# A change to a kernel

A Trainium2 kernel in Tile. Each change is traced through the code before it is run; then its result is given, and at the end why.

## The inputs

From the reference program:

~~~python
D_MODEL = 4096
BATCH = 1
SEQ = 256
DEPTH = 2
N_EVEN = (DEPTH + 1) // 2
N_ODD = DEPTH // 2
EPS = 1e-6
ROPE_THETA = 500000.0
HEAD_DIM = 128
ROT_DIM = HEAD_DIM // 4
S5_WIDTH = D_MODEL // 4
S5_GROUP = 16
S5_GROUPS = S5_WIDTH // S5_GROUP
S5_STATE = 64
DIL_PATTERNS = ((128, 1), (512, 4), (2048, 16))
N_DIL = len(DIL_PATTERNS)
DIL_HEADS = D_MODEL // 512
DIL_WIDTH = DIL_HEADS * HEAD_DIM
EVEN_IN = 2 * S5_WIDTH + 3 * N_DIL * DIL_WIDTH + DIL_WIDTH
EVEN_MIX = S5_WIDTH + DIL_WIDTH
MLA_HEADS = D_MODEL // HEAD_DIM
MLA_NOPE = HEAD_DIM - ROT_DIM
MLA_V = HEAD_DIM
Q_RANK = 1536
KV_RANK = 512
IDX_HEADS = D_MODEL // 128
IDX_DIM = 128
IDX_TOPK_MAX = 256
Q_BLOCK = 128
C_WIDTH = MLA_HEADS * MLA_V
ODD_IN = Q_RANK + KV_RANK + ROT_DIM + IDX_DIM + IDX_HEADS + C_WIDTH
kernel_name = 'hybrid_s5_dilated_dsa_trunk'
~~~

The reference program's inputs, by name, type and shape:

~~~text
x: float32 [1, 256, 4096]
even_norm: float32 [1, 4096]
even_w_in: float32 [1, 4096, 12288]
s5_lambda_re: float32 [1, 64, 64]
s5_lambda_im: float32 [1, 64, 64]
s5_log_step: float32 [1, 64]
s5_b_re: float32 [1, 64, 64, 16]
s5_b_im: float32 [1, 64, 64, 16]
s5_c_re: float32 [1, 64, 16, 64]
s5_c_im: float32 [1, 64, 16, 64]
s5_d: float32 [1, 1024]
s5_glu_w: float32 [1, 1024, 1024]
s5_glu_b: float32 [1, 1024]
even_w_out: float32 [1, 2048, 4096]
odd_norm: float32 [1, 4096]
odd_w_in: float32 [1, 4096, 6336]
mla_q_norm: float32 [1, 1536]
mla_kv_norm: float32 [1, 512]
idx_k_norm: float32 [1, 128]
mla_w_uq: float32 [1, 1536, 4096]
mla_w_uk: float32 [1, 512, 32, 96]
mla_w_uv: float32 [1, 512, 32, 128]
idx_w_q: float32 [1, 1536, 4096]
odd_w_out: float32 [1, 4096, 4096]
final_norm: float32 [4096]
~~~

## The kernel

This version passes the check below. Parts that the changes do not touch are left out, as marked.

~~~python
import math
import numpy as np
import concourse.bass as bass
import concourse.tile as tile
from concourse import mybir
F32 = mybir.dt.float32
F32R = mybir.dt.float32r
I32 = mybir.dt.int32
AF = mybir.ActivationFunctionType
OP = mybir.AluOpType
D = 4096
L = 256
EPS = 1e-6
# ... lines 14 to 16 left out
NPAIR = 32
# ... lines 18 to 39 left out
_f = [('ge', 32), ('go', 32), ('gq', 12), ('gkv', 4), ('lre', 32), ('lim', 32), ('lst', 32),
      ('sd', 8), ('nv', 32), ('rope', 128), ('ropi', 192)]
SP = {}
# ... lines 43 to 46 left out
SPW = _o
def _blocks(n):
    k = -(-n // 512)
    out, o = [], 0
    for i in range(k):
        w = min(-(-n // (k * 16)) * 16, n - o)
        out.append((o, w))
        o += w
    return out
def head_cols(h):
    c = []
    for g in range(3):
        for j in range(2):
            b = 2 * S5W + g * 3 * 1024 + j * 1024 + h * HD
            c.append(np.arange(b, b + HD))
    for g in range(3):
        b = 2 * S5W + g * 3 * 1024 + 2 * 1024 + h * HD
        c.append(np.arange(b, b + HD))
    b = 2 * S5W + 9 * 1024 + h * HD
    c.append(np.arange(b, b + HD))
    return np.concatenate(c)
def column_plan():
# ... lines 69 to 81 left out
    for g in range(8):
# ... lines 83 to 85 left out
        uq.append(np.concatenate(c))
# ... lines 87 to 92 left out
def pack_weight(w, chunks, kper, korder=None):
    kt = w.shape[0] // 128
    korder = korder or list(range(kt))
    w3 = w.reshape(kt, 128, w.shape[1])
    out = []
    for cols in chunks:
        for s in range(0, kt, kper):
            blk = w3[korder[s:s + kper]][:, :, cols]
            out.append(blk.transpose(1, 0, 2).reshape(-1))
    return np.concatenate(out)
def lay_out(inp):
# ... lines 104 to 106 left out
    a['xtok'] = np.ascontiguousarray(x)
    a['xT'] = np.ascontiguousarray(x.T.reshape(8, 4, 128, L).transpose(0, 2, 1, 3).reshape(8, 128, 4 * L))
# ... lines 109 to 116 left out
    a['w_uk'] = pack_weight(f['mla_w_uk'][0].reshape(KVR, -1), plan['uk'], 2)
    a['w_uv'] = pack_weight(f['mla_w_uv'][0].reshape(KVR, -1), plan['uv'], 2)
    a['w_odd_out'] = np.concatenate([pack_weight(f['odd_w_out'][0], plan['odd_out'][:3], 1),
                                     pack_weight(f['odd_w_out'][0], plan['odd_out'][3:], 2)])
    sp = np.zeros((128, SPW), np.float32)
    def put(n, v):
        sp[:, SP[n][0]:SP[n][1]] = v
    put('ge', f['even_norm'][0].reshape(32, 128).T)
    put('go', f['odd_norm'][0].reshape(32, 128).T)
    put('gq', f['mla_q_norm'][0].reshape(12, 128).T)
    put('gkv', f['mla_kv_norm'][0].reshape(4, 128).T)
    def pairs(v):
        return v.reshape(NPAIR, 128).T
# ... lines 130 to 132 left out
    put('sd', f['s5_d'][0].reshape(8, 128).T)
# ... lines 134 to 137 left out
    rope = np.concatenate([c, c, -s, s], 1).reshape(2, 128, 64).transpose(1, 0, 2).reshape(128, 128)
    put('rope', rope)
    r2 = rope.reshape(128, 2, 64)
    put('ropi', np.concatenate([np.concatenate([r2[64:, 0]] * 2), r2[:, 1], r2[:, 1]], 1))
    a['sp'] = sp
    i = np.arange(128)[:, None]
    j = np.arange(128)[None, :]
    mk = np.zeros((128, 3, 256), np.float32)
    for g, dil in enumerate((1, 4, 16)):
        same = (i - j) % dil == 0
# ... lines 148 to 151 left out
        mk[:, g, :128] = np.where(off & same, 0.0, NEG)
        mk[:, g, 128:] = np.where((j <= i) & same, 0.0, NEG)
    a['mk'] = mk.reshape(128, 768)
    a['ident'] = np.eye(128, dtype=np.float32)
    def blockdiag(re, im):
        o = np.zeros((128, NPAIR, 2, 32), np.float32)
        for r, v in enumerate((re, im)):
            v4 = v.reshape(NPAIR, 2, 64, 16)
            for half in range(2):
                o[half * 64:(half + 1) * 64, :, r, half * 16:(half + 1) * 16] = v4[:, half].transpose(1, 0, 2)
# ... lines 162 to 168 stand in the diff
    return {k: np.ascontiguousarray(v) for k, v in a.items()}
SHAPES = {
# ... lines 171 to 177 stand in the diff
    def __init__(self, name, w, off, ks, kper, ncols, act, evac, req=None, begin=None):
        self.name, self.w, self.off, self.ks, self.kper, self.ncols = name, w, off, ks, kper, ncols
# ... lines 180 to 183 left out
class Side:
    def __init__(self):
        self.jobs = []
    def add(self, gen, rate=1.0, first=False):
        j = [gen, rate, 0.0, False]
        self.jobs.insert(0, j) if first else self.jobs.append(j)
        return j
# ... lines 191 to 198 left out
    def advance(self):
        for j in list(self.jobs):
            j[2] += j[1]
            while j[2] >= 1.0 and not j[3]:
                j[2] -= 1.0
                self.step(j)
    def finish(self, j):
        while not j[3]:
# ... lines 207 to 210 left out
def _build(nc, tc, t, debug):
    from contextlib import ExitStack
    ctx = ExitStack()
    with ctx:
        cp = ctx.enter_context(tc.tile_pool(name="const", bufs=1))
        big = ctx.enter_context(tc.tile_pool(name="big", bufs=1))
        st = ctx.enter_context(tc.tile_pool(name="stream", bufs=1))
# ... lines 218 to 220 left out
        V, A, G, T, DMA = nc.vector, nc.scalar, nc.gpsimd, nc.tensor, nc.sync
        banks = [ps.tile([128, 512], F32, name=f"bank{i}") for i in range(8)]
        x2d = dr.tile([L, D], F32, name="x2d") if debug is None or 'x2' not in debug else debug['x2']
        gated = dr.tile([128, 2, D], F32, name="gated") if debug is None or 'gate' not in debug else debug['gate']
# ... lines 225 to 231 left out
        sp = cp.tile([128, SPW], F32, name="sp")
        ident = cp.tile([128, 128], F32, name="ident")
# ... lines 234 to 237 left out
        def spc(n, i=None):
            a, b = SP[n]
            return sp[:, a:b] if i is None else sp[:, a + i:a + i + 1]
        rope = spc('rope').rearrange("p (t c) -> p t c", t=2)
        steps = []
        side = Side()
        def add_chunk(c):
            n = len(c.ks) // c.kper
# ... lines 246 to 257 stand in the diff
                cs = slice(k * wd // parts, (k + 1) * wd // parts)
                DMA.dma_start(r[:, cs], src[:, cs])
            raw[i] = r
        def split(i, parts=1):
            c = steps[i][0]
            wd = c.kper * c.ncols
            r = raw.pop(i)
            if c.defer and steps[i][1] >= len(c.ks) // c.kper - c.defer:
                h = u['f'].tile([128, wd], F32R, name="dh", bufs=c.defer)
                l = u['f'].tile([128, wd], F32R, name="dl", bufs=c.defer)
            else:
                h = st.tile([128, wd], F32R, name="wh", tag="wh", bufs=3)
# ... lines 270 to 277 stand in the diff
                nb = len(c.blocks)
                c.banks = [[banks[main_set[(rot['main'] + q * nb + b) % len(main_set)]] for b in range(nb)]
                           for q in range(2)]
                rot['main'] += 2 * nb
            hls = hl.pop(i)
            n = len(c.ks) // c.kper
            if c.half:
                half_products(c, s, hls)
                return
            if not c.defer or s < n - c.defer:
                for q in range(2):
                    products(c, s, q, hls)
                return
            c.kept = getattr(c, 'kept', []) + [(s, hls)]
            products(c, s, 0, hls)
            if last:
                c.mid(c)
                for s, hls in c.kept:
                    products(c, s, 1, hls)
# ... lines 297 to 304 left out
        def products(c, s, q, hls):
            h, l = hls
            tok = slice(q * 128, (q + 1) * 128)
            n = len(c.ks) // c.kper
            for kk in range(c.kper):
                xh, xl = c.act(c.ks[s * c.kper + kk])
                f0 = s == 0 and kk == 0
                l0 = s == n - 1 and kk == c.kper - 1
                b0 = kk * c.ncols
                for b, (o, n_) in enumerate(c.blocks):
                    acc = c.banks[q][b][:, :n_]
                    T.matmul(acc, xh[:, tok], h[:, b0 + o:b0 + o + n_], start=f0, stop=False)
                    T.matmul(acc, xh[:, tok], l[:, b0 + o:b0 + o + n_], start=False, stop=False)
                for b, (o, n_) in enumerate(c.blocks):
                    acc = c.banks[q][b][:, :n_]
                    T.matmul(acc, xl[:, tok], h[:, b0 + o:b0 + o + n_], start=False, stop=l0)
        def split_to(hi, lo, src, scale=None):
            split_all([(hi, lo, src, scale)])
        def split_all(parts):
            for hi, lo, src, scale in parts:
                if scale is None:
                    A.activation(hi, src, AF.Copy)
                else:
                    A.activation(hi, src, AF.Copy, scale=scale)
            for hi, lo, src, scale in parts:
                if scale is None:
                    V.tensor_tensor(lo, src, hi.bitcast(F32), op=OP.subtract)
                else:
                    V.scalar_tensor_tensor(lo, src, scale, hi.bitcast(F32), op0=OP.mult, op1=OP.subtract)
# ... lines 334 to 348 left out
        def rstd_of(y, sums, n):
            v = tmp2[:, 0, :]
            total(v, sums)
            G.tensor_scalar(v, v, 1.0 / n, EPS, op0=OP.mult, op1=OP.add)
            rsqrt(y, v)
        def factor_of(f, sums, n):
# ... lines 355 to 359 left out
            G.tensor_scalar(v, v, EPS, None, op0=OP.add)
# ... lines 361 to 368 left out
        def scaled(d, src, scale, k):
            if k == 0:
                if scale is None:
                    A.activation(d, src, AF.Copy)
                else:
                    A.activation(d, src, AF.Copy, scale=scale)
            elif scale is None:
                V.tensor_copy(d, src)
            else:
                V.tensor_scalar(d, src, scale, None, op0=OP.mult)
# ... lines 379 to 383 left out
        def rope_tabs(n):
            c = rope[:, :, None, 0:32].to_broadcast([128, 2, n, 32])
            s = rope[:, :, None, 32:64].to_broadcast([128, 2, n, 32])
            return c, s
        ep = ctx.enter_context(ExitStack())
        e = ep.enter_context(tc.tile_pool(name="even", bufs=1))
        xh = big.tile([128, 32, L], F32R, name="xh", tag="xh")
        xl = big.tile([128, 32, L], F32R, name="xl", tag="xl")
# ... lines 392 to 405 stand in the diff
                kt = 4 * i + k
                split_to(xh[:, kt, :], xl[:, kt, :], p[:, k * L:(k + 1) * L], spc('ge', kt))
        def sums_gen():
            xt = t['xtok'].rearrange("(t p) c -> p t c", p=128)
            for _ in range(7):
                yield
            for i in range(4):
                g = e.tile([128, 2, 1024], F32, name="xs", tag="A")
                DMA.dma_start(g, xt[:, :, i * 1024:(i + 1) * 1024])
# ... lines 415 to 419 left out
            rstd_of(rstd, ss[:, :, 0:4], D)
            yield
        s5 = {}
        def tiny(name):
            return e.tile([128, NPAIR], F32, name=name)
        def pexp(out, x, a, b, ki, c):
# ... lines 426 to 441 left out
            yield
            V.tensor_copy(ki, b)
# ... lines 444 to 454 stand in the diff
                w[n] = e.tile([128, 2, 4, 32], F32, name="t_" + n, tag=n)
            na, nb = w['m1'][:, 0], w['m1'][:, 1]
            kk, z = w['m2'][:, 0], w['m2'][:, 1]
            s, c = w['sc'][:, 0], w['sc'][:, 1]
            p8 = slice(b4 * 4, b4 * 4 + 4)
            nv = spc('nv')[:, None, :].to_broadcast([128, 4, 32])
            V.tensor_tensor(na, nv, s5['ta'][:, p8, None].to_broadcast([128, 4, 32]), op=OP.mult)
            V.tensor_tensor(nb, nv, s5['tb'][:, p8, None].to_broadcast([128, 4, 32]), op=OP.mult)
# ... lines 463 to 483 left out
            s5['ab', b4] = ab
            yield
            q8 = e.tile([128, 6, 4], F32, name="q8")
            mag, lr, li = s5['mag'][:, p8], s5['lr'][:, p8], spc('lim')[:, p8]
# ... lines 488 to 501 left out
            V.tensor_tensor(ci, ci, tt, op=OP.subtract)
            V.tensor_tensor(ci, ci, den, op=OP.mult)
            yield
            bp = bps.pop(b4)
            if b4 + 1 < 8:
                bp_dma(b4 + 1)
            bb = e.tile([128, 2, 4, 32], F32, name="bb")
            tm = w['n2'][:, 0]
            crb = cr[:, :, None].to_broadcast([128, 4, 32])
            cib = ci[:, :, None].to_broadcast([128, 4, 32])
            G.tensor_tensor(bb[:, 0], bp[:, :, 0], crb, op=OP.mult)
            G.tensor_tensor(tm, bp[:, :, 1], cib, op=OP.mult)
            G.tensor_tensor(bb[:, 0], bb[:, 0], tm, op=OP.subtract)
            G.tensor_tensor(bb[:, 1], bp[:, :, 1], crb, op=OP.mult)
            G.tensor_tensor(tm, bp[:, :, 0], cib, op=OP.mult)
# ... lines 517 to 519 left out
            s5['bb', b4] = bb
        def s5_operands(b4):
            bb = s5.pop(('bb', b4))
            bk = side_bank()
            for r in range(2):
# ... lines 525 to 538 stand in the diff
            tab = e.tile([128, 2, 16, 16], F32, name="tab", bufs=2)
            n2 = e.tile([128, 2, 16, 16], F32, name="n2", tag="n2")
            a2 = ab[:, :, q, 16:32]
            bc = ab[:, 0, q, 0:16]
            bs = ab[:, 1, q, 0:16]
            G.tensor_tensor(tab, a2[:, :, :, None].to_broadcast([128, 2, 16, 16]),
                            bc[:, None, None, :].to_broadcast([128, 2, 16, 16]), op=OP.mult)
            for r in range(2):
                G.tensor_tensor(n2[:, r], a2[:, 1 - r, :, None].to_broadcast([128, 16, 16]),
                                bs[:, None, :].to_broadcast([128, 16, 16]), op=OP.mult)
            G.tensor_tensor(tab[:, 0], tab[:, 0], n2[:, 0], op=OP.subtract)
            G.tensor_tensor(tab[:, 1], tab[:, 1], n2[:, 1], op=OP.add)
            s5['tab', p] = tab.rearrange("p r a b -> p r (a b)")
        def s5_prep():
            for _ in range(5):
# ... lines 554 to 556 left out
            w5 = e.tile([128, 4, NPAIR], F32, name="w5", tag="sc")
            dt, a, b, cc = (w5[:, k] for k in range(4))
            ki = e.tile([128, NPAIR], I32, name="s5ki", tag="n2")
            s5.update(lr=lr, mag=mag, ta=ta, tb=tb)
            yield from pexp(dt, spc('lst'), a, b, ki, cc)
            G.tensor_scalar(lr, spc('lre'), -1e-4, None, op0=OP.min)
            G.tensor_tensor(ta, lr, dt, op=OP.mult)
            yield from pexp(mag, ta, a, b, ki, cc)
            G.tensor_tensor(ta, spc('lim'), dt, op=OP.mult)
# ... lines 566 to 572 left out
            G.tensor_tensor(tb, ta, a, op=OP.subtract)
# ... lines 574 to 577 left out
        def s5_main(stage):
            for i in range(4):
                bk = side_bank()
                for k in range(2):
                    ct = 2 * i + k
                    for q in range(2):
                        T.transpose(bk[:, k * L + q * 128:k * L + (q + 1) * 128],
                                    stage[:, q, ct * 128:(ct + 1) * 128], ident)
# ... lines 586 to 592 stand in the diff
            for b4 in range(8):
# ... lines 594 to 600 stand in the diff
                        s5_angle_table(p + 1)
                    tab = s5.pop(('tab', p))
                    bk = side_bank()
                    bu = bk.rearrange("p (r c) -> p r c", r=2)
                    for r in range(2):
                        T.matmul(bu[:, r], stk[0:96, 0, j, r * 128:(r + 1) * 128], stk[0:96, 1, j, :], start=True, stop=True)
                    m1 = e.tile([128, 2, L], F32, name="m1", tag="m1")
                    m2 = e.tile([128, 2, L], F32, name="m2", tag="m2")
                    sc = e.tile([128, 2, L], F32, name="sc", tag="sc")
# ... lines 610 to 615 stand in the diff
                    yield
# ... lines 617 to 629 stand in the diff
                else:
                    yield
                bk = side_bank()
# ... lines 633 to 648 stand in the diff
            cur['yl'] = big.tile([128, 8, L], F32R, name="yl", tag="mla")
            for k in range(0, 8, 2):
                split_to(cur['yh'][:, k:k + 2, :], cur['yl'][:, k:k + 2, :], yT[:, k:k + 2, :], 0.5)
                yield
        def even_head(h, stage):
            zs = stage[:, :, 1152:1280]
            mx = e.tile([128, 2, 3], F32, name="mx")
            sm = e.tile([128, 4, 2], F32, name="sm")
            v6 = stage[:, :, 0:768].rearrange("p t (n c) -> p t n c", n=6)[:, :, :, 0:32]
            c6, s6 = rope_tabs(6)
            for q in range(2):
                rr = e.tile([128, 2, 6, 32], F32, name="rr", tag="n2")
                rope_to(G, v6[:, q], rr[:, 0], rr[:, 1], c6[:, q], s6[:, q])
                if q == 0:
# ... lines 663 to 668 stand in the diff
            S = e.tile([128, 3, 384], F32, name="S", tag="SP", bufs=2)
            qk = {}
            def tr(g):
                bk = side_bank()
                for a in range(2):
                    for q in range(2):
                        T.transpose(bk[:, a * L + q * 128:a * L + (q + 1) * 128],
                                    stage[:, q, (2 * g + a) * 128:(2 * g + a + 1) * 128], ident)
                o = e.tile([128, 2, L], F32, name="qkT", bufs=2)
                A.activation(o, bk.rearrange("p (a c) -> p a c", a=2), AF.Copy)
                qk[g] = o
            def score(g):
# ... lines 681 to 684 left out
                V.tensor_tensor_reduce(S[:, g, 0:128], bk[:, 0:128], mk[:, g, 128:256], 1.0, NEG,
                                       OP.add, OP.max, mx[:, 0, g:g + 1])
                V.tensor_tensor_reduce(S[:, g, 128:384], bk[:, 128:384], mk[:, g, :], 1.0, NEG,
# ... lines 688 to 697 left out
            V.tensor_scalar(sm[:, 0], sm[:, 0], -SCALE, None, op0=OP.mult)
            A.activation(S[:, :, 0:128], S[:, :, 0:128], AF.Exp, bias=sm[:, 0, 0:1], scale=SCALE,
# ... lines 700 to 705 stand in the diff
            yield
            PT = e.tile([128, 3, 384], F32, name="PT", tag="SP", bufs=2)
            for g in range(3):
                bk = side_bank()
                for a in range(3):
                    T.transpose(bk[:, a * 128:(a + 1) * 128], S[:, g, a * 128:(a + 1) * 128], ident)
                A.activation(PT[:, g, :], bk[:, :384], AF.Copy)
                yield
            bk = side_bank()
            for g in range(3):
                T.matmul(bk[:, 0:128], PT[:, g, 0:128], stage[:, 0, 768 + g * 128:896 + g * 128],
                         start=(g == 0), stop=(g == 2))
            for g in range(3):
                for a in range(2):
                    T.matmul(bk[:, 128:256], PT[:, g, 128 + a * 128:256 + a * 128],
                             stage[:, a, 768 + g * 128:896 + g * 128],
# ... lines 722 to 728 left out
            for q in range(2):
                T.transpose(bk[:, q * 128:(q + 1) * 128], ob[:, q], ident)
            split_to(mhb[:, h, :], mlb[:, h, :], bk[:, :L])
            yield
        cur = {}
        def act_x(k):
            return xh[:, k, :], xl[:, k, :]
        woff = 0
        def req_u(k):
            while cur['xdone'] < k // 4:
                side.step(cur['x'])
        def x_gen():
            cur['xdone'] = 0
# ... lines 742 to 768 stand in the diff
            def f(c):
                u0 = 8 * i
# ... lines 771 to 781 left out
                for h in range(NH_E):
                    if u0 <= 10 * h + 9 < u0 + 8:
                        half = ring[:, :, 10 * (h % 2):10 * (h % 2) + 10, :].rearrange("p t n c -> p t (n c)")
                        cur['head', h] = side.add(even_head(h, half), 0.56, first=True)
            return f
        for i in range(10):
            add_chunk(Chunk(f'h{i}', 'w_even_in', woff, list(range(32)), 1, 1024, act_x, evac_heads(i)))
            woff += D * 1024
        def evac_z(c):
            side.finish(cur['head', NH_E - 1])
            side.finish(s5['job'])
# ... lines 793 to 805 left out
        def begin_glu():
            gb = e.tile([128, 1024], F32, name="gb", tag="SP", bufs=2)
            DMA.dma_start(gb, t['glub'].to_broadcast([128, 1024]))
            cur['gb'] = gb
        def evac_glu(c):
# ... lines 811 to 813 left out
            for q in range(2):
                for b in range(2):
                    src = c.banks[q][b]
                    tg = ('tab', 'tab', 'm1', 'm2')[2 * q + b]
                    th = e.tile([128, 512], F32, name="gt", tag=tg, bufs=2 if tg == 'tab' else 1)
                    V.tensor_tensor(th, src, gb[:, b * 512:(b + 1) * 512], op=OP.add)
                    A.activation(th, th, AF.Tanh, scale=0.5)
                    ths.append((th, z[:, q, b * 512:(b + 1) * 512]))
            mha = big.tile([128, 8, L], F32R, name="mha", tag="mha")
            mla = big.tile([128, 8, L], F32R, name="mla", tag="mla")
            cur['mha'], cur['mla'] = mha, mla
            cur['adone'] = 0
            def aout():
# ... lines 827 to 831 left out
                for i in range(4):
                    bk = side_bank()
                    for k in range(2):
                        ct = 2 * i + k
                        for q in range(2):
                            T.transpose(bk[:, k * L + q * 128:k * L + (q + 1) * 128],
                                        z[:, q, ct * 128:(ct + 1) * 128], ident)
# ... lines 839 to 841 left out
                    split_to(mha[:, 2 * i:2 * i + 2, :], mla[:, 2 * i:2 * i + 2, :], tm)
# ... lines 843 to 848 left out
        def act_mix(k):
            if k < 8:
                return cur['mha'][:, k, :], cur['mla'][:, k, :]
            return mhb[:, k - 8, :], mlb[:, k - 8, :]
        def req_mix(k):
            if k < 8:
                while cur['adone'] <= k or (k == 7 and not cur['aj'][3]):
                    side.step(cur['aj'])
        xres = {}
        def req_eo(i):
            def f(k):
                req_mix(k)
                if k == (7 if i == 0 else 9):
                    r = e.tile([128, 2, 1024], F32, name="x2s", tag="AB"[i % 2])
                    DMA.dma_start(r, t['xtok'].rearrange("(t p) c -> p t c", p=128)[:, :, i * 1024:(i + 1) * 1024])
                    xres[i] = r
            return f
        def evac_eo(i):
            def f(c):
                if i >= 2:
                    side.finish(cur['x2j', i - 2])
                if i == 0:
                    cur['x2h'] = big.tile([128, 32, L], F32R, name="x2h", tag="xh")
                    cur['x2l'] = big.tile([128, 32, L], F32R, name="x2l", tag="xl")
# ... lines 873 to 879 left out
                def g():
                    for q in range(2):
                        sq = e.tile([128, 1024], F32, name="sq", tag="SP", bufs=2)
                        A.activation(sq, r[:, q], AF.Square, accum_out=ss[:, q, i:i + 1])
                    yield
                    for u in range(4):
                        bk = side_bank()
                        for k in range(2):
                            ct = 2 * u + k
                            for q in range(2):
                                T.transpose(bk[:, k * L + q * 128:k * L + (q + 1) * 128],
                                            r[:, q, ct * 128:(ct + 1) * 128], ident)
# ... lines 892 to 904 left out
        od = {}
# ... lines 906 to 938 left out
        def evac_a1(c):
# ... lines 940 to 942 left out
            od['mk'] = o.tile([128, 128], F32, name="cmask")
# ... lines 944 to 946 left out
            stage = o.tile([128, 2, 1024], F32, name="a1", tag="A", bufs=2)
            evac_scaled(c, lambda q: stage[:, q], None)
            def g():
                for q in range(2):
                    sq = o.tile([128, 1024], F32, name="sq")
# ... lines 952 to 955 left out
        def evac_a2(c):
            o = od['p']
            stage = o.tile([128, 2, 1024], F32, name="a2", tag="A", bufs=2)
            evac_scaled(c, lambda q: stage[:, q], None)
            def g():
                for q in range(2):
                    sq = o.tile([128, 1024], F32, name="sq")
                    for k in range(2):
                        cs = slice(512 * k, 512 * k + 512)
                        A.activation(sq[:, cs], stage[:, q, cs], AF.Square, accum_out=ss[:, q, 1 + k:2 + k])
# ... lines 966 to 969 left out
                yield from cq_split(stage, 0, 4, 8, norm_col)
                for q in range(2):
                    V.tensor_scalar(stage[:, q, 512:1024], stage[:, q, 512:1024], fkv[:, q:q + 1], None, op0=OP.mult)
                yield
                yield from cq_split(stage, 512, 4, 12, norm_col)
            od['j2'] = side.add(g(), 0.5)
        def evac_a3(c):
            o = od['p']
            stage = o.tile([128, 2, 192], F32, name="a3")
            evac_scaled(c, lambda q: stage[:, q], None)
# ... lines 980 to 983 left out
            def g():
                for q in range(2):
                    sq = o.tile([128, 1024], F32, name="sq")
                    A.activation(sq[:, 0:HD], stage[:, q, c_ki:c_wi], AF.Square, accum_out=ss[:, q, 4:5])
# ... lines 988 to 991 left out
                for q in range(2):
                    V.tensor_scalar(krope[:, q], stage[:, q, c_kr:c_ki], rstd[:, q:q + 1], None, op0=OP.mult)
                    V.scalar_tensor_tensor(kn[:, q], stage[:, q, c_ki:c_wi], fki[:, q:q + 1], od['gki'],
                                           op0=OP.mult, op1=OP.mult)
                    V.tensor_scalar(wi[:, q], stage[:, q, c_wi:c_wi + NH], rstd[:, q:q + 1],
# ... lines 997 to 1004 left out
                for q in range(2):
                    T.transpose(bk[:, q * 128:(q + 1) * 128], kn[:, q], ident)
                A.activation(kiT, bk[:, :L], AF.Copy)
# ... lines 1008 to 1012 left out
                A.activation(od['wi0'][0:64], wi[64:128, 0, 0:16], AF.Copy)
                A.activation(od['wi0'][64:128], wi[64:128, 0, 16:32], AF.Copy)
                yield
                od['cqp'] = o.tile([128, 12, 128], F32R, name="cqp")
                for k, tl in enumerate('hl'):
                    cs = slice(64 * k, 64 * k + 64)
                    G.tensor_copy(od['cqp'][:, 0:8, cs], od['ca_' + tl][:, :, 64:128])
                    G.tensor_copy(od['cqp'][:, 8:12, cs], od['cb_' + tl][:, 0:4, 64:128])
# ... lines 1021 to 1023 left out
        add_chunk(Chunk('a2', 'w_odd_in', D * 1024, list(range(32)), 1, 1024, act_x2, evac_a2))
        add_chunk(Chunk('a3', 'w_odd_in', 2 * D * 1024, list(range(32)), 4, 192, act_x2, evac_a3))
        off = D * (2048 + 192)
# ... lines 1027 to 1046 left out
        def gate_chunk(i):
            add_chunk(Chunk(f'g{i}', 'w_odd_in', goff + i * D * 1024, list(range(32)), 1, 1024, act_x2, evac_gate(i)))
        gate_chunk(0)
        def idx_all():
            o = od['p']
            qt = {}
            def tr(p):
                stage = od['iq', p // 4]
                j = p % 4
                bk = side_bank()
                for k, u0 in enumerate((j, 4 + j, 8 + j)):
                    T.transpose(bk[:, k * 128:(k + 1) * 128], stage[:, u0 * 128:(u0 + 1) * 128], ident)
                qt[p] = o.tile([128, 384], F32, name="iqT", bufs=2)
                A.activation(qt[p], bk[:, :384], AF.Copy)
            def score(p):
                q = qt.pop(p)
                rl = o.tile([128, 640], F32, name="irl", bufs=2)
                bk = side_bank()
                T.matmul(bk[:, 0:128], q[:, 0:128], od['kiT'][:, 0:128], start=True, stop=True)
                T.matmul(bk[:, 128:384], q[:, 128:256], od['kiT'], start=True, stop=True)
                A.activation(rl[:, 0:384], bk[:, :384], AF.Relu)
                bk = side_bank()
                T.matmul(bk[:, 0:256], q[:, 256:384], od['kiT'], start=True, stop=True)
                A.activation(rl[:, 384:640], bk[:, :256], AF.Relu)
                for k, (d, s0, s1, w) in enumerate(((od['acc0'], 0, 128, od['wi0'][:, p:p + 1]),
                                                    (od['acc'][:, 128:384], 128, 384, od['wi'][:, 1, p:p + 1]),
                                                    (od['acc'][:, 128:384], 384, 640, od['wi'][:, 1, 16 + p:17 + p]))):
                    if p == 0 and k < 2:
                        V.tensor_scalar(d, rl[:, s0:s1], w, None, op0=OP.mult)
                    else:
                        V.scalar_tensor_tensor(d, rl[:, s0:s1], w, d, op0=OP.mult, op1=OP.add)
            for p in range(NH // 2 + 1):
                if p < NH // 2:
# ... lines 1080 to 1086 stand in the diff
                    yield
                if p > 0:
                    score(p - 1)
                    yield
        def begin_iq(i):
            def f():
                if i == 0:
                    o = od['p']
                    side.finish(od['j3'])
                    od['acc'] = o.tile([128, 384], F32, name="iacc")
# ... lines 1097 to 1103 stand in the diff
                o = od['p']
# ... lines 1105 to 1111 stand in the diff
                for b in range(2):
                    scaled(stage[:, (1 + b) * 512:(2 + b) * 512], c.banks[1][b], None, b % 2)
                r1 = o.tile([128, 3, 4, 32], F32, name="ir1")
                r2 = o.tile([128, 3, 4, 32], F32, name="ir2")
                v = stage.rearrange("p (t n c) -> p t n c", t=3, n=4)[:, :, :, 0:32]
                tab = spc('ropi').rearrange("p (t c) -> p t c", t=3)
# ... lines 1118 to 1124 stand in the diff
        def topk():
            o = od['p']
            while not od['ij'][3]:
                yield
            acc, cm = od['acc'], od['mk']
            ah = o.tile([128, 128], F32, name="ah")
            A.activation(ah[64:128], od['acc0'][0:64], AF.Copy)
# ... lines 1132 to 1161 left out
        def open_u():
# ... lines 1163 to 1168 left out
            oh = big.tile([128, 32, L], F32R, name="oh", tag="xh")
            ol = big.tile([128, 32, L], F32R, name="ol", tag="xl")
# ... lines 1171 to 1174 left out
            for kb in u['k']:
                V.tensor_copy(kb[:, :, :, 96:128], krope[:, :, None, :].to_broadcast([128, 2, 4, 32]))
# ... lines 1177 to 1181 left out
        def evac_uk(g):
            def f(c):
                kb = u['k'][g % 2]
                for q in range(2):
                    src = c.banks[q][0][:, :384].rearrange("p (h c) -> p h c", h=4)
                    if q == 0:
                        A.activation(kb[:, q, :, 0:96], src, AF.Copy)
                    else:
                        V.tensor_copy(kb[:, q, :, 0:96], src)
            return f
        def evac_uv(g):
            def f(c):
                while g >= 3 and u['pv'] < 4 * (g - 2):
# ... lines 1195 to 1199 left out
                DMA.dma_start(gt, gated[:, :, g * 512:(g + 1) * 512])
# ... lines 1201 to 1203 left out
        def evac_uq(g):
            def f(c):
# ... lines 1206 to 1208 left out
                while g >= 2 and u['tr'] < 4 * (g - 1):
# ... lines 1210 to 1219 left out
        def mla_all():
            p = u['p']
            st_ = {}
            def s_tr(h):
                q4, ks = u['q', h // 4], u['k'][h // 4 % 2]
                bk = side_bank()
                for q in range(2):
                    T.transpose(bk[:, q * 128:(q + 1) * 128], q4[:, q, h % 4], ident)
                for q in range(2):
                    T.transpose(bk[:, L + q * 128:L + (q + 1) * 128], ks[:, q, h % 4], ident)
                o = p.tile([128, 2, L], F32, name="uqk", bufs=2)
                A.activation(o, bk.rearrange("p (a c) -> p a c", a=2), AF.Copy)
# ... lines 1232 to 1249 left out
            def s_pt(h):
                S, sm = st_['S', h]
                bk = side_bank()
                for a in range(3):
                    T.transpose(bk[:, a * 128:(a + 1) * 128], S[:, a * 128:(a + 1) * 128], ident)
# ... lines 1255 to 1257 left out
            def s_pv(h):
# ... lines 1259 to 1262 left out
                hs = slice((h % 4) * 128, (h % 4 + 1) * 128)
# ... lines 1264 to 1272 left out
            def s_ot(h):
                ob = st_.pop(('ob', h))
                bk = side_bank()
                for q in range(2):
                    T.transpose(bk[:, q * 128:(q + 1) * 128], ob[:, q], ident)
                split_to(u['oh'][:, h, :], u['ol'][:, h, :], bk[:, :L])
                u['odone'] = h + 1
            stages = [s_tr, s_sc, s_pt, s_pv, s_ot]
            for k in range(NH + len(stages) - 1):
                while k < NH and u['ready'] <= k // 4:
                    yield
                if k == 0:
                    for _ in range(4):
# ... lines 1286 to 1302 left out
        def req_oo(i):
            c0, c1 = OUT_COLS[i]
# ... lines 1305 to 1311 stand in the diff
                        u['stack'] = ctx.enter_context(ExitStack())
                        u['f'] = u['stack'].enter_context(tc.tile_pool(name="final", bufs=1))
                        for q in range(2):
                            for b in range(2):
                                fin[q, b] = big.tile([128, 2048], F32, name=f"x3_{q}{b}",
                                                     tag=('mha', 'mla', 'mhb', 'mlb')[2 * q + b])
# ... lines 1318 to 1320 left out
                    DMA.dma_start(r, xd[:, :, c0:c1])
# ... lines 1322 to 1324 left out
                    DMA.dma_start(gf, t['gfin'][:, c0:c1].to_broadcast([128, c1 - c0]))
# ... lines 1326 to 1335 left out
        def add_residual(c, i, q):
            c0, c1 = OUT_COLS[i]
            r, gf = fin['r', i][:, q], fin['g', i]
            parts = []
            for b, (o, n) in enumerate(c.blocks):
# ... lines 1341 to 1344 left out
                parts.append((d, gf[:, o:o + n]))
            return parts
        def finish_token(c, q):
            c0, c1 = OUT_COLS[4]
            d, r, gg = out_col(q, c0, c1), fin['r', 4][:, q], fin['g', 4]
            V.tensor_tensor(d, c.banks[q][0], r, op=OP.add)
# ... lines 1351 to 1362 stand in the diff
                    V.scalar_tensor_tensor(o, o, y, gg, op0=OP.mult, op1=OP.mult)
                elif k % 2 == 0:
                    V.tensor_scalar(o, o, y, None, op0=OP.mult)
                else:
                    A.activation(o, o, AF.Copy, scale=y)
                if k != 3:
                    p0 = 3072 if k == 4 else p0
                    (A if k == 1 else DMA).dma_start(t['out'][q * 128:(q + 1) * 128, p0:p1], out_col(q, p0, p1))
        def evac_oo(i):
            def f(c):
# ... lines 1373 to 1375 left out
                parts = add_residual(c, i, 0) + add_residual(c, i, 1)
                def g():
                    for d, gg in parts:
# ... lines 1379 to 1383 left out
        for i, (c0, c1) in enumerate(OUT_COLS):
            c = Chunk(f'oo{i}', 'w_odd_out', off, list(range(32)), 1 if i < 3 else 2, c1 - c0, act_o, evac_oo(i),
                      req=req_oo(i), begin=begin_oo(i))
            if i == 4:
                c.defer, c.mid = DEFER, lambda c: finish_token(c, 0)
# ... lines 1389 to 1402 stand in the diff
        warm = e.tile([128, 512], F32, name="warm", tag="m1")
        V.memset(warm, 0.0)
        for _ in range(3):
            T.matmul(banks[7], warm[:, 0:128], warm, start=True, stop=True)
# ... lines 1407 to 1424 stand in the diff
            matmul(i)
            if last:
# ... lines 1427 to 1429 left out
def kernel(**inputs):
# ... lines 1431 to 1438 left out
    t['out'] = nc.dram_tensor("out", (L, D), F32, kind="ExternalOutput").ap()
    build(nc, t)
    r = run_bass_kernel_spmd(nc, [arrays], core_ids=[0])
    return r.results[0]["out"].reshape(1, L, D)
~~~

## The check

Each version is built for the chip and then run in the instruction-level simulator with its race detector on. The run must end, and the outputs must be finite and agree with the reference within bounds. A version can fail by a data race, a semaphore race, a deadlock, NaN or inf, wrong values, a read of memory that it has not written, or a refusal by the build. The simulator fills memory that was never written with NaN and refuses most reads of bytes that still belong to an earlier tile. Tile gives a tile its slot at its first write; tiles of one tag take their slots in the order in which the code first writes them, while other ready work may be reordered; a deadlock over slots is found when the kernel is built. The race detector takes semaphore waits and drains, with what follows from them, as order. Queue order serves between TensorE's matmuls and transposes, except in the row-tile case below; on another engine it does not order a compute instruction's write after an earlier compute instruction's read, whatever the distance. It also counts as data races, when nothing orders them, two engines on one PSUM bank and 32-partition quadrant, reads included; two matmuls from different row tiles of one tiling mode into one bank and quadrant; and two Pool instructions in which different Q7 cores both read or both write the same 16 partitions, the cores being counted from each operand's start partition. A wait on an engine's compute instruction covers its earlier compute instructions. Most reads of SBUF or PSUM bytes last written under another tensor's name are refused, padding included.

## Change 1, to the kernel above

~~~diff
--- before.py
+++ after.py
@@ -162,7 +162,9 @@
         return o
     a['bpad'] = np.ascontiguousarray(
         blockdiag(f['s5_b_re'][0], f['s5_b_im'][0]).reshape(128, 8, 256).transpose(1, 0, 2))
-    a['cpad'] = blockdiag(f['s5_c_re'][0].transpose(0, 2, 1), f['s5_c_im'][0].transpose(0, 2, 1)).reshape(128, 2048)
+    a['cpad'] = np.ascontiguousarray(
+        blockdiag(f['s5_c_re'][0].transpose(0, 2, 1), f['s5_c_im'][0].transpose(0, 2, 1))
+        .reshape(128, 8, 256).transpose(1, 0, 2))
     a['glub'] = f['s5_glu_b'][0].reshape(1, 1024)
     a['gkidx'] = f['idx_k_norm'][0].reshape(1, HD)
     a['gfin'] = f['final_norm'].reshape(1, D)
@@ -171,7 +173,7 @@
     'xtok': (L, D), 'xT': (8, 128, 1024), 'w_even_in': (D * 12288,), 'w_glu': (1024 * 1024,),
     'w_even_out': (2048 * D,), 'w_odd_in': (D * 6336,), 'w_iq': (QR * D,), 'w_uq': (QR * D,),
     'w_uk': (KVR * 3072,), 'w_uv': (KVR * D,), 'w_odd_out': (D * D,), 'sp': (128, SPW),
-    'mk': (128, 768), 'ident': (128, 128), 'bpad': (8, 128, 256), 'cpad': (128, 2048),
+    'mk': (128, 768), 'ident': (128, 128), 'bpad': (8, 128, 256), 'cpad': (8, 128, 256),
     'glub': (1, 1024), 'gkidx': (1, HD), 'gfin': (1, D),
 }
 class Chunk:
@@ -246,12 +248,13 @@
             for i in range(n):
                 steps.append((c, i, i == 0, i == n - 1))
         raw, hl = {}, {}
+        now = [0]
         def n_steps(c):
             return len(c.ks) // c.kper
         def dma(i, parts=1):
             c, s, _, _ = steps[i]
             wd = c.kper * c.ncols
-            r = st.tile([128, wd], F32, name="wr", tag="wr", bufs=3)
+            r = st.tile([128, wd], F32, name="wr", tag="wr", bufs=4)
             o = c.off + s * 128 * wd
             src = t[c.w][o:o + 128 * wd].rearrange("(p c) -> p c", p=128)
             for k in range(parts):
@@ -270,8 +273,15 @@
                 l = st.tile([128, wd], F32R, name="wl", tag="wl", bufs=3)
             for k in range(parts):
                 cs = slice(k * wd // parts, (k + 1) * wd // parts)
-                split_to(h[:, cs], l[:, cs], r[:, cs])
+                A.activation(h[:, cs], r[:, cs], AF.Copy)
             hl[i] = (h, l)
+            def low():
+                for k in range(parts):
+                    cs = slice(k * wd // parts, (k + 1) * wd // parts)
+                    V.tensor_tensor(l[:, cs], r[:, cs], h[:, cs].bitcast(F32), op=OP.subtract)
+            if parts > 1:
+                low()
+            return low
         def matmul(i):
             c, s, first, last = steps[i]
             if first:
@@ -392,14 +402,14 @@
         mhb = big.tile([128, 8, L], F32R, name="mhb", tag="mhb")
         mlb = big.tile([128, 8, L], F32R, name="mlb", tag="mlb")
         mk = cp.tile([128, 3, 256], F32, name="mk", tag="mk")
-        cpad = big.tile([128, NPAIR, 2, 32], F32, name="cpad", tag="mha")
+        sfs = big.tile([128, 4, 2, L], F32, name="sfs", tag="mha")
         stk = big.tile([128, 2, 4, L], F32R, name="stk", tag="mla")
         yT = e.tile([128, 8, L], F32, name="yT", tag="B")
         xpiece = {}
         def x_dma(i, k0=0, k1=4):
             if k0 == 0:
                 xpiece[i] = e.tile([128, 1024], F32, name="xp", tag="SP", bufs=2)
-            DMA.dma_start(xpiece[i][:, k0 * L:k1 * L], t['xT'][i][:, k0 * L:k1 * L])
+            (A if i == 0 else DMA).dma_start(xpiece[i][:, k0 * L:k1 * L], t['xT'][i][:, k0 * L:k1 * L])
         def x_split(i, k0=0, k1=4):
             p = xpiece[i]
             for k in range(k0, k1):
@@ -444,11 +454,13 @@
             V.tensor_scalar(ki, ki, 23, None, op0=OP.logical_shift_left)
             V.tensor_tensor(out, out, ki.bitcast(F32), op=OP.mult)
             yield
-        bps = {}
+        bps, cbs = {}, {}
         def bp_dma(b4):
             bp = e.tile([128, 4, 2, 32], F32, name="bp")
             DMA.dma_start(bp, t['bpad'][b4].rearrange("p (a r c) -> p a r c", a=4, r=2))
-            bps[b4] = bp
+            cb = e.tile([128, 4, 2, 32], F32, name="cb", bufs=2)
+            DMA.dma_start(cb, t['cpad'][b4].rearrange("p (a r c) -> p a r c", a=4, r=2))
+            bps[b4], cbs[b4] = bp, cb
         def s5_tables(b4):
             w = {}
             for n in ('m1', 'm2', 'sc', 'n2'):
@@ -525,14 +537,14 @@
                 T.transpose(bk[:, r * 128:(r + 1) * 128], bb[:, r].rearrange("p a c -> p (a c)"), ident)
             hi = e.tile([128, 2, L], F32R, name="uhl")
             for w, (src, second, low) in enumerate(((bk[:, 0:L], 1, 2), (yT[:, b4, :], 2, 1))):
-                A.activation(hi[:, w], src, AF.Copy)
-                for j in range(4):
-                    A.activation(stk[0:32, w, j, :], src[32 * j:32 * j + 32], AF.Copy)
-                for j in range(4):
-                    rows = slice(32 * j, 32 * j + 32)
-                    V.tensor_tensor(stk[32 * low:32 * low + 32, w, j, :], src[rows], hi[rows, w].bitcast(F32), op=OP.subtract)
+                lo = e.tile([128, L], F32R, name="ulo")
+                split_to(hi[:, w], lo, src)
+                yield
+                for k, part in ((0, hi[:, w]), (low, lo)):
+                    for j in range(4):
+                        A.activation(stk[32 * k:32 * k + 32, w, j, :], part[32 * j:32 * j + 32].bitcast(F32), AF.Copy)
+                    yield
                 G.tensor_copy(stk[32 * second:32 * second + 32, w], stk[0:32, w])
-                yield
         def s5_angle_table(p):
             ab = s5['ab', p // 4]
             q = p % 4
@@ -586,7 +598,6 @@
                 A.activation(yT[:, 2 * i:2 * i + 2, :], bk.rearrange("p (k c) -> p k c", k=2), AF.Copy)
                 yield
             yield from s5_tables(0)
-            V.tensor_scalar(cpad[:, :, 1], cpad[:, :, 1], -1.0, None, op0=OP.mult)
             yield from s5_operands(0)
             s5_angle_table(0)
             yield
@@ -594,7 +605,7 @@
                 if b4 + 1 < 8:
                     for _ in s5_tables(b4 + 1):
                         yield
-                sfs = []
+                G.tensor_scalar(cbs[b4][:, :, 1], cbs[b4][:, :, 1], -1.0, None, op0=OP.mult)
                 for j in range(4):
                     p = 4 * b4 + j
                     if p + 1 < NPAIR:
@@ -610,6 +621,7 @@
                     cc = tab[:, 0:1, :].to_broadcast([128, 2, L])
                     V.tensor_tensor(m1, bu, cc, op=OP.mult)
                     V.tensor_tensor(m2[:, 0], bu[:, 1], tab[:, 1], op=OP.mult)
+                    yield
                     V.tensor_tensor(m2[:, 1], bu[:, 0], tab[:, 1], op=OP.mult)
                     V.tensor_tensor(m1[:, 0], m1[:, 0], m2[:, 0], op=OP.add)
                     V.tensor_tensor(m1[:, 1], m1[:, 1], m2[:, 1], op=OP.subtract)
@@ -617,13 +629,14 @@
                     mg = s5['mag'][:, p:p + 1].to_broadcast([128, L])
                     for r in range(2):
                         V.tensor_tensor_scan(sc[:, r], mg, m1[:, r], 0.0, op0=OP.mult, op1=OP.add)
-                    sf = e.tile([128, 2, L], F32, name="sf", bufs=4)
+                    yield
+                    sf = sfs[:, j]
                     V.tensor_tensor(sf, sc, cc, op=OP.mult)
                     V.tensor_tensor(m2[:, 0], sc[:, 1], tab[:, 1], op=OP.mult)
+                    yield
                     V.tensor_tensor(m2[:, 1], sc[:, 0], tab[:, 1], op=OP.mult)
                     V.tensor_tensor(sf[:, 0], sf[:, 0], m2[:, 0], op=OP.subtract)
                     V.tensor_tensor(sf[:, 1], sf[:, 1], m2[:, 1], op=OP.add)
-                    sfs.append(sf)
                     yield
                 if b4 + 1 < 8:
                     yield from s5_operands(b4 + 1)
@@ -633,16 +646,18 @@
                 for r in range(2):
                     for j in range(4):
                         rows = slice(32 * j, 32 * j + 32)
-                        T.matmul(bk[rows, :L], cpad[:, 4 * b4 + j, r, :], sfs[j][:, r, :], start=(r == 0), stop=(r == 1))
+                        T.matmul(bk[rows, :L], cbs[b4][:, j, r, :], sfs[:, j, r, :], start=(r == 0), stop=(r == 1))
                 y = yT[:, b4, :]
                 V.scalar_tensor_tensor(y, y, spc('sd', b4), bk[:, :L], op0=OP.mult, op1=OP.add)
                 yield
                 g1 = e.tile([128, L], F32, name="g1", tag="m1")
                 g2 = e.tile([128, L], F32, name="g2", tag="m2")
                 A.activation(g1, y, AF.Square)
+                yield
                 V.tensor_scalar(g1, g1, 0.044715, 1.0, op0=OP.mult, op1=OP.add)
                 V.tensor_tensor(g1, g1, y, op=OP.mult)
                 A.activation(g2, g1, AF.Tanh, scale=math.sqrt(2.0 / math.pi))
+                yield
                 V.scalar_tensor_tensor(y, g2, 1.0, y, op0=OP.add, op1=OP.mult)
                 yield
             cur['yh'] = big.tile([128, 8, L], F32R, name="yh", tag="mha")
@@ -663,6 +678,7 @@
                     yield
             zt = e.tile([128, 2, 128], F32, name="zt", tag="ob")
             A.activation(zt, zs, AF.Tanh, scale=0.5)
+            yield
             V.scalar_tensor_tensor(zs, zt, 1.0, zs, op0=OP.add, op1=OP.mult)
             yield
             yield
@@ -700,6 +716,7 @@
                          accum_out=sm[:, 1, 0:1])
             A.activation(S[:, :, 128:384], S[:, :, 128:384], AF.Exp, bias=sm[:, 0, 1:2], scale=SCALE,
                          accum_out=sm[:, 1, 1:2])
+            yield
             V.reciprocal(sm[:, 2], sm[:, 1])
             V.tensor_scalar(sm[:, 2], sm[:, 2], 0.5, None, op0=OP.mult)
             yield
@@ -742,27 +759,24 @@
             for i in range(1, 8):
                 if i + 1 < 8:
                     x_dma(i + 1)
-                p = xpiece[i].rearrange("p (k c) -> p k c", k=4)
-                G.tensor_tensor(p, p, spc('ge')[:, 4 * i:4 * i + 4, None].to_broadcast([128, 4, L]), op=OP.mult)
-                yield
                 for k in (0, 2):
-                    kt = slice(4 * i + k, 4 * i + k + 2)
-                    split_to(xh[:, kt, :], xl[:, kt, :], p[:, k:k + 2])
-                cur['xdone'] = i
-                yield
+                    split_all([(xh[:, 4 * i + j, :], xl[:, 4 * i + j, :], xpiece[i][:, j * L:(j + 1) * L], spc('ge', 4 * i + j))
+                               for j in (k, k + 1)])
+                    if k == 2:
+                        cur['xdone'] = i
+                    yield
         def begin_u():
             cur['xdone'] = 0
             s5['prep'] = side.add(s5_prep(), 0.6)
             cur['sums'] = side.add(sums_gen(), 0.8)
-            cur['x'] = side.add(x_gen(), 1.0)
+            cur['x'] = side.add(x_gen(), 0.7, first=True)
         def evac_u(c):
             side.finish(cur['sums'])
             side.finish(s5['prep'])
             stage = e.tile([128, 2, 1024], F32, name="ustage", tag="A")
             evac_scaled(c, lambda q: stage[:, q], rstd)
-            DMA.dma_start(cpad, t['cpad'].rearrange("p (a r c) -> p a r c", a=NPAIR, r=2))
             DMA.dma_start(mk, t['mk'].rearrange("p (g c) -> p g c", g=3))
-            s5['job'] = side.add(s5_main(stage), 0.5)
+            s5['job'] = side.add(s5_main(stage), 0.96)
         add_chunk(Chunk('u', 'w_even_in', 0, list(range(32)), 1, 1024, act_x, evac_u, req=req_u, begin=begin_u))
         woff = D * 1024
         def evac_heads(i):
@@ -1080,7 +1094,7 @@
                     while od['iready'] <= p // 4:
                         yield
                     if p % 4 == 0:
-                        for _ in range(5):
+                        while now[0] < od['iat'] + 4:
                             yield
                     tr(p)
                     od['itr'] = p + 1
@@ -1097,7 +1111,7 @@
                     od['acc0'] = o.tile([128, 128], F32, name="iacc0")
                     G.memset(od['acc'][0:64, 0:128], 0.0)
                     od['iready'] = od['itr'] = 0
-                    od['ij'] = side.add(idx_all(), 1.4)
+                    od['ij'] = side.add(idx_all(), 1.0)
             return f
         def evac_iq(i):
             def f(c):
@@ -1105,7 +1119,7 @@
                 while i >= 2 and od['itr'] < 4 * (i - 1):
                     side.step(od['ij'])
                 stage = o.tile([128, 1536], F32, name="iqs", tag="Q", bufs=2)
-                lo = o.tile([64, 2, 512], F32, name="iqlo")
+                lo = o.tile([64, 2, 512], F32, name="iqlo", tag="sq")
                 for b in range(2):
                     A.activation(lo[:, b], c.banks[0][b][64:128, :], AF.Copy)
                     V.tensor_tensor(stage[64 * b:64 * b + 64, 0:512], c.banks[0][b][0:64, :], lo[:, b], op=OP.add)
@@ -1118,7 +1132,7 @@
                 rope_to(G, v, r1, r2, tab[:, :, None, 0:32].to_broadcast([128, 3, 4, 32]),
                         tab[:, :, None, 32:64].to_broadcast([128, 3, 4, 32]))
                 od['iq', i] = stage
-                od['iready'] = i + 1
+                od['iready'], od['iat'] = i + 1, now[0]
                 if i == 3:
                     od['tk'] = side.add(topk(), 1.0)
             return f
@@ -1305,7 +1319,7 @@
             def f(k):
                 while u['odone'] <= k:
                     side.step(u['j'])
-                if k == 20:
+                if k == (8 if i == 4 else 20):
                     if i == 0:
                         side.finish(u['j'])
                         u['stack'].close()
@@ -1351,12 +1365,12 @@
             V.scalar_tensor_tensor(r, d, 1.0, d, op0=OP.mult, op1=OP.mult, accum_out=ss[:, q, 7:8])
             v, y, a = tmp2[:, 0, q:q + 1], rstd[:, q:q + 1], tmp2[:, 3, q:q + 1]
             V.tensor_reduce(v, ss[:, q, :], op=OP.add, axis=mybir.AxisListType.X)
-            G.tensor_scalar(v, v, 1.0 / D, EPS, op0=OP.mult, op1=OP.add)
+            V.tensor_scalar(v, v, 1.0 / D, EPS, op0=OP.mult, op1=OP.add)
             G.tensor_tensor(y, v, mhalf[:, 0:1], op=OP.pow)
-            G.tensor_tensor(a, y, y, op=OP.mult)
-            G.tensor_tensor(a, a, v, op=OP.mult)
-            G.tensor_scalar(a, a, -0.5, 1.5, op0=OP.mult, op1=OP.add)
-            G.tensor_tensor(y, y, a, op=OP.mult)
+            V.tensor_tensor(a, y, y, op=OP.mult)
+            V.tensor_tensor(a, a, v, op=OP.mult)
+            V.tensor_scalar(a, a, -0.5, 1.5, op0=OP.mult, op1=OP.add)
+            V.tensor_tensor(y, y, a, op=OP.mult)
             for k, (p0, p1) in enumerate(((0, 1024), (1024, 2048), (2048, 3072), (3072, 3584), (3584, 4096))):
                 o = out_col(q, p0, p1)
                 if k == 4:
@@ -1389,14 +1403,15 @@
             add_chunk(c)
             off += D * (c1 - c0)
         a0, b0 = SP['ge']
-        DMA.dma_start(sp[:, a0:b0], t['sp'][:, a0:b0])
         x_dma(0, 0, 1)
+        A.dma_start(sp[:, a0:b0], t['sp'][:, a0:b0])
         dma(0, 2)
+        dma(1, 2)
         x_dma(0, 1, 4)
-        DMA.dma_start(sp[:, b0:], t['sp'][:, b0:])
-        dma(1)
         dma(2)
         x_dma(1)
+        dma(3)
+        DMA.dma_start(sp[:, b0:], t['sp'][:, b0:])
         DMA.dma_start(ident, t['ident'])
         G.memset(mhalf, -0.5)
         A.activation(tmp2[:, 0, :], mhalf, AF.Exp)
@@ -1407,18 +1422,20 @@
         x_split(0, 0, 1)
         split(0, 2)
         x_split(0, 1, 4)
-        split(1)
+        split(1, 2)
         n = len(steps)
         for i in range(n):
             c, s, first, last = steps[i]
-            if i + 2 < n:
-                split(i + 2)
-            if i + 3 < n:
-                dma(i + 3)
+            now[0] = i
+            low = split(i + 2) if i + 2 < n else None
+            if i + 4 < n:
+                dma(i + 4)
             if first and c.begin:
                 c.begin()
             if not ((first or last) and n_steps(c) >= 8):
                 side.advance()
+            if low:
+                low()
             if c.req:
                 for kk in range(c.kper):
                     c.req(c.ks[s * c.kper + kk])
~~~

### Trace

1. Hunks in order.
- `cpad` relaid as (8,128,256).
- `now` added; tag `wr` 3 to 4 bufs.
- `split` keeps the ScalarE high part; the VectorE low part moves into `low()`.
- SBUF `cpad` removed; `sfs` [128,4,2,L] takes tag `mha`.
- `x_dma(0)` issues from ScalarE.
- `bp_dma` also loads `cb` (bufs=2).
- `s5_operands` uses a new `ulo` and ScalarE copies into `stk`.
- Negation moves to GpSimd on `cbs[b4]`; `sf` becomes `sfs[:, j]`; new yields.
- Yields in `even_head`.
- `x_gen` folds the gain into `split_all`; job rates change.
- `idx_all` waits on `now`; `iqlo` joins tag `sq`; `iat` set.
- `req_oo(4)` fires at k=8.
- `finish_token` ops move to VectorE.
- Prologue reordered; main loop prefetches `dma(i + 4)` and calls `low()` late.

2. Is any low part skipped? `split(0, 2)` and `split(1, 2)` have parts > 1, so `low()` runs inside and the returned closure is dropped. The loop calls `split(i + 2)` with parts=1 and runs `low()` once, two trips before `matmul(i + 2)` reads `l`. Each step gets its low part exactly once.

3. Do the `wr` slots suffice? The prologue loads raw 0..3, four slots; splits 0 and 1 finish with raw 0 and 1. Trip 0: high(2), `dma(4)` takes raw0's slot, low(2). Trip 10: live are raw 12, 13, 14, and raw 11 was last read by low(11) on trip 9. That is three of four slots, and no DMA waits on a later-traced reader. The last trips are guarded by `i + 4 < n` and `if low`. `wl` is first written in step order.

4. `cpad` layout. `blockdiag` gives [128,32,2,32]; reshape (128,8,256) makes index b4 hold pairs 4·b4..4·b4+3, as with `bpad`. So `cbs[b4][:, j, r, :]` equals the old `cpad[:, 4 * b4 + j, r, :]`, shape [128,32], fp32. The negation runs once per b4, SBUF only, legal on GpSimd, after the DMA and before the matmuls.

5. Are two `cb` slots enough? `s5_tables(b4)` contains `if b4 + 1 < 8: bp_dma(b4 + 1)`. Order in `s5_main`:
- `bp_dma(0)`, whose call is left out, writes cb0 before `bps.pop(0)`: slot 1.
- `yield from s5_tables(0)` calls `bp_dma(1)`: cb1, slot 2.
- Loop b4=0 begins with `s5_tables(1)`, which calls `bp_dma(2)`: cb2 is traced while cb0 and cb1 are both unread.
- cb0's last reader is `T.matmul(bk[rows, :L], cbs[b4][:, j, r, :], sfs[:, j, r, :], ...)` at the end of b4=0.

Three tiles overlap in trace order with two slots. The same holds for b4 up to 5; at b4=6, `s5_tables(7)` loads nothing. `bp` with bufs=1 differs: bp1 has been read inside the `s5_tables(1)` call, by GpSimd lines traced after `bp_dma(2)`, which depend on nothing downstream.

6. Does the overlap close a cycle? cb2's write waits for the release of cb0, that is, the b4=0 matmuls. These need `sfs`, the scans, `stk`, `tab`, the negated cb0 and a side bank. None reads cb2, whose first use is the negation at b4=2. The side work is, however, interleaved with the main stream, and slots tie it to main matmuls that need `wr` loads from the same `DMA` queue. The distance: four pairs of five yields, plus about six in `s5_operands(1)`, about 26 side steps at rate 0.96, so about 27 main steps, against a prefetch of four. If the cb2 load held the sync queue at its traced place, the weight loads behind it would stall, and side banks or tags shared with head jobs could tie the b4=0 matmuls to them. But a tile gets its slot at its first write, same-tag order is kept only within the tag, and other ready work may be reordered. The `wr` loads are another tag and pass the unslotted cb2 load. cb2 is issued after cb0's release and is needed a whole block later. No cycle follows from the printed lines; `side_bank` is left out.

7. `sfs` on tag `mha`: 4·2·256·4 = 8192 bytes, equal to old `cpad` (32·2·32·4). Writers are VectorE lines for j=0..3, before the matmuls. The next block's rewrite is a write after read on one tile, tracked by Tile. `yh` takes the tag after the loop, when `sfs` has no later reader.

8. `stk` rows. w=0 has second=1, low=2: rows 0:32 hi, 32:64 hi, 64:96 lo. w=1 has second=2, low=1: hi, lo, hi. The 96-row matmul sums hi·hi + hi·lo + lo·hi, as before. `lo` is subtracted over 128 partitions with both inputs starting at 0. The ScalarE copies shift partitions in 32-steps, as `ah[64:128]` and the old hi copy do, and write F32R from values already rounded. `ulo` has one slot: the w=0 reads are traced before the w=1 write. The new yield holds `bk` one side step longer: both `split_to` reads of `bk` precede that yield, so the bank is not read after it.

9. Yields inside a pair leave `bu` read after a yield: `V.tensor_tensor(m2[:, 1], bu[:, 0], tab[:, 1], ...)`. The banks are long-lived tiles, so a rotation that hands `bk` to another job in that gap would give wrong values. At rate 0.96 the gap is one or two advances; the head job at 0.56 steps about once and takes about one bank. A clash needs the rotation to wrap within that gap. The size of the side set is left out; with 1024-column chunks using four main banks, up to four remain, so a wrap is not shown.

10. `x_gen`: the scale operand matches `x_split`; `xdone` is set after the second pair; `req_u` steps until ready. With `xp` bufs=2, `x_dma(i + 1)` reuses piece i-1's slot, fully read. `sp[:, b0:]` loads later but is traced before every reader. ScalarE may issue DMAs.

11. `idx_all`: `iat` is set with `iready`. A forced `side.step` loop with `now` fixed would spin: `evac_iq(2)` needs `itr` ≥ 4, with `iat` from chunk 1. At rate 1.0, a chunk gives roughly ten advances if it has 12 steps; two are spent waiting, leaving `itr` near 8. The wait is satisfied anyway once `now` is four past `iat`, which holds at any later evacuation. `topk` yields rather than forcing.

12. `iqlo` is 4096 bytes per partition, equal to `sq` [128,1024]; both bufs=1; `lo[:, b]` is written before its read. `side.finish(od['j3'])` precedes it; where `j2` ends is left out.

13. `req_oo(4)`: kper=2 gives k=8 at s=4. The tags of `r` and `gf` are left out, so an overlap with chunk 3's side job cannot be tested. `finish_token` moves are plain VectorE ops on SBUF columns.

14. Space: +4096 `wr`, +2048 `cb`, +1024 `ulo`; −8192 `sf`, −4096 `iqlo`. In the final phase only +4096 remains; the total cannot be formed.

15. Weighing. No fault is certain. The riskiest access is the cb2 load, a third tile on a two-slot tag; it is closed because no instruction before `T.matmul(..., cbs[b4][:, j, r, :], ...)` of b4=0 needs cb2 and other tags may pass it. A slot deadlock is the main remaining risk, then bank reuse under `bu`, then space. A pass is forecast.

Verdict before the run: it passes the check (chance of passing: 57 in 100).

### Result

The version deadlocked.

~~~text
DeadlockException: Deadlock detected!
Tile cb_1476 (needed by I-1477, InstDMACopy from kernel.py::462) is waiting for a slot of tag 'cb' (without tag= or offset=, a tile's tag is its name) of pool 'even' (bufs=2); all of that tag's slots are held by cb_1151, cb_391.
Tile tab_1695 (needed by I-1697, InstTensorTensor from kernel.py::556) is waiting for a slot of tag 'tab' (without tag= or offset=, a tile's tag is its name) of pool 'even' (bufs=2); all of that tag's slots are held by tab_1331, tab_1540.
If the tiles on a line above must be live at the same time, raise bufs= for their tag or give some of them another tag.
  line 1457, in kernel: build(nc, t)
  line 211, in build: with tile.TileContext(nc) as tc:
~~~

## Trying a fix

Tag `cb` has two slots, held by cb_391 and cb_1151 (blocks 0 and 1), while cb_1476 (block 2) waits. Block 0 opens with `s5_tables(1)`, whose `bp_dma(2)` writes that third tile; the first is last read by the `cbs[b4]` matmuls closing block 0. The change's `cb = e.tile(..., bufs=2)` set this off. Likely the waiting load holds the sync queue: later `wr` loads stop, the splits starve within about four steps, and VectorE never reaches pair 0's last reads of tab_1331. Hence tab_1695 (pair 2) waits behind tab_1331 and tab_1540, pairs 0 and 1. A repair can give the load a free slot or one freed by earlier-traced reads. `tab` needs no more: it holds pairs p and p + 1. A third `cb` slot keeps the early prefetch, which moving the load would shorten.

~~~diff
--- before.py
+++ after.py
@@ -459,5 +459,5 @@
             bp = e.tile([128, 4, 2, 32], F32, name="bp")
             DMA.dma_start(bp, t['bpad'][b4].rearrange("p (a r c) -> p a r c", a=4, r=2))
-            cb = e.tile([128, 4, 2, 32], F32, name="cb", bufs=2)
+            cb = e.tile([128, 4, 2, 32], F32, name="cb", bufs=3)
             DMA.dma_start(cb, t['cpad'][b4].rearrange("p (a r c) -> p a r c", a=4, r=2))
             bps[b4], cbs[b4] = bp, cb
~~~

With three slots cb2 has a free one, and cb3, written at the start of block 1, takes cb0's, whose readers are already traced; later blocks repeat this. The slot costs 1024 bytes per partition: `wr` 4096, `cb` 3072 and `ulo` 1024 equal the 8192 that `sf` gave up, so space in the even phase should hold. Remaining risks are `bu` read after a new yield, and the earlier load in `req_oo(4)`, whose tags are left out. Chance of passing: 69 in 100.

The patched version passed the check.

The run confirms that a third `cb` slot ends the deadlock; the patched version was not run on a chip. It cures the fault for the check, and the prefetch stays where the change put it, at the price of 1024 bytes per partition. That the waiting load held the sync queue, with splits starved within about four steps, was a guess that rests partly on left-out lines, and the pass does not test it.

## Why change 1 failed

The rule that decides the case: in straight-line code with no manual dependency on later work, and as far as that slot goes, a load that waits for a slot is safe when the reads that free the slot are traced before it. When they are traced after it, the build succeeds only if they can be ordered without anything that the load holds back. It rests on what the check states: a tile gets its slot at its first write, and a deadlock over slots is found when the kernel is built.

Before the change the C block was one resident `cpad`, loaded once, so no load in the loop waited for a slot on its account. `bp` does wait in the same helper, but its reads follow within `s5_tables`.

On a chip. The build stops while the instructions are being ordered, so no program exists and nothing reaches a chip.

The trace in hindsight. Step 5 counted three tiles on two slots. Step 6 dismissed the count: "The `wr` loads are another tag and pass the unslotted cb2 load." It took "may be reordered" as a guarantee that whatever is traced after the blocked load can overtake it, and no printed line gives that. A load placed about a block of side steps ahead of the reads that free its slot, on the queue that also feeds the main steps, was reason enough to forecast a deadlock if the load holds that queue at its traced place. Step 15 called the cb2 load "closed" while it kept a slot deadlock as the main remaining risk. A smaller slip is in step 8: the new yield does not hold `bk` a side step longer, since the last reads of `bk` come before it, as the same step says.

Step 5 is right about `bp`. The patched version passes with the bank, `iqlo` and `req_oo(4)` lines unchanged and with one more `cb` slot, so those suspicions, and the one about space, were not faults for the check.

To carry over. When a change adds a prefetched tile to an existing prefetch helper, count how many tiles of its tag lie between load and last read in trace order. If the count exceeds `bufs` and the freeing reader is far downstream, expect a slot deadlock at build unless that reader can be shown to be ordered without anything that the waiting load holds back.
